# A change to a kernel

A Trainium2 kernel in raw Bass. Each change is traced through the code before it is run; then its result is given, and at the end why.

## The inputs

From the reference program:

~~~python
D_MODEL = 1024
BATCH = 1
SEQ = 256
DEPTH = 1
CTX_LEN = 256
GRID_W = 64
A_HEADS = 4
A_DK = 128
A_DV = 128
A_KW = A_HEADS * A_DK
A_VW = A_HEADS * A_DV
A_CHUNK = 64
B_GROUPS = 4
B_GW = 128
B_W = B_GROUPS * B_GW
B_CHUNK = 2 * GRID_W
D_FF = -(-8 * D_MODEL // (3 * 256)) * 256
N_MOD = 6
EPS = 1e-6
CTX_STATE_COLS = 2 * A_KW + A_VW
SPLIT_IDX = (A_KW, 2 * A_KW, 2 * A_KW + A_VW, 3 * A_KW + A_VW, 3 * A_KW + 2 * A_VW,
             3 * A_KW + 2 * A_VW + B_W, 3 * A_KW + 2 * A_VW + 2 * B_W,
             3 * A_KW + 2 * A_VW + 2 * B_W + D_MODEL)
IN_COLS = 3 * A_KW + 2 * A_VW + 2 * B_W + 2 * D_MODEL
DEPTH_2 = 2
N_MIXERS = 2
N_SB_LAYERS = (DEPTH_2 + 1) // 2
N_MLA_LAYERS = DEPTH_2 // 2
Q_BLOCK = 128
SB_HEADS = 16
SB_HEAD_DIM = D_MODEL // SB_HEADS
MLA_HEADS = 16
MLA_Q_LORA = 256
MLA_KV_LORA = 128
MLA_NOPE_DIM = 64
MLA_ROPE_DIM = 32
MLA_V_DIM = 64
ROPE_THETA = 10000.0
D_FF_2 = 2816
FFN_RESIDUAL_WEIGHT = 0.5
N_NORMS_PER_LAYER = 6
def setup_inputs(seed=0):
    out = dict(first_inputs(seed))
    for name, value in second_inputs(seed + 1).items():
        if name != "x":
            out[name + "_2"] = value
    return out
def setup_inputs(seed=0):
    import zlib
    import numpy as np
    out = dict(_drawn_inputs(seed))
    spreads = {}
    factors = {'ctx': 4.762,
     'c_ctx': 6.229,
     'b_mod': 3.159,
     'g_norm_a': 2.827,
     'ln_v_g': 5.714,
     'ln_v_b': 36.357,
     'b_s': 3.184,
     'mla_q_norm_2': 3.235}
    for name, (base, spread) in spreads.items():
        noise = np.random.default_rng([zlib.crc32(name.encode()), seed]).standard_normal(out[name].shape)
        drawn = base * np.exp(spread * noise) if base else spread * noise
        out[name] = __import__('jax').numpy.asarray(drawn.astype(out[name].dtype))
    for name, factor in factors.items():
        out[name] = (out[name] * factor).astype(out[name].dtype)
    return out
~~~

## The kernel

This version passes the check below. Parts that the changes do not touch are left out, as marked.

~~~python
from contextlib import ExitStack
import concourse.bass as bass
from concourse import mybir
F32 = mybir.dt.float32
F32R = mybir.dt.float32r
I32 = mybir.dt.int32
ALU = mybir.AluOpType
ACT = mybir.ActivationFunctionType
AX = mybir.AxisListType.X
P = 128
T = 256
D = 1024
KD = D // P
# ... lines 14 to 18 left out
UP = 44
FFN = {0: 0, 1: 1, 3: 2, 4: 3, 6: 4}
# ... lines 21 to 53 left out
    def sig(self, kind, *of):
        n = self.count[kind] = self.count.get(kind, 0) + 1
        assert self.value.setdefault((kind, *of), n) == n, (kind, of)
        return (self.sems.get(kind), 1)
    def at(self, kind, *of):
        return (self.sems[kind], self.value[kind, *of]) if self.known else (None, 0)
# ... lines 60 to 63 left out
class Ring:
    def __init__(self, tiles):
        self.tiles, self.i, self.place, self.free = tiles, 0, {}, {}
    def take(self, name, free):
        i, self.i = self.i, self.i + 1
        self.place[name] = i % len(self.tiles)
        self.free[i] = free
        return self.tiles[i % len(self.tiles)], self.free.get(i - len(self.tiles))
    def of(self, name):
        return self.tiles[self.place.get(name, 0)]
# ... lines 74 to 82 left out
    def wait_ge(self, sem, value):
        if sem is not None and self.met.get(sem.num, 0) < value:
            self.met[sem.num] = value
            self.eng.wait_ge(sem, value)
def build(nc, a, out):
    plan = weight_plan()
    chunk = {(kind, i): j for j, (kind, i, _) in enumerate(plan)}
    ctx = ExitStack()
    with ctx:
        base = [nc.sbuf_base]
        def at_(name, shape, off, dt=F32):
            return nc.alloc_sbuf_tensor_at(name, shape, dt, offset=off)
# ... lines 95 to 98 left out
        def sem(name):
            return ctx.enter_context(nc.semaphore(name))
# ... lines 101 to 103 left out
        SILH = fixed("SILH", 32, F32R, [P, 8, 4])
        MOD = fixed("MOD", 96, shape=[P, 48, 2])
        VEC = fixed("VEC", 64)
        LBV = fixed("LBV", 48)
# ... lines 108 to 110 left out
        X = fixed("X", 2048, shape=[P, 2, 1024])
        XF = at_("XF", [P, KD, T], x_at)
        GROW = [fixed(f"GROW{i}", 1024) for i in range(2)]
        slot_at = (base[0] + 31) // 32 * 32
# ... lines 115 to 123 left out
        RB = tmp("RB", 0, T, 2)
        SQ = tmp("SQ", 2, T, 3)
        ACC = tmp("ACC", 5, T, 2)
        TA = tmp("TA", 7, T, 2)
        SS = at_("SS", [P, 12, P], tmp_at)
        SL = tmp("SL", 0, T, 2)
        GG = tmp("GG", 2, T, 2)
        Y = tmp("Y", 4, 512, 2)
        RS = Ring([VEC[:, 16 + 2 * i:18 + 2 * i] for i in range(2)])
        RT = Ring([VEC[:, 20 + 2 * i:22 + 2 * i] for i in range(2)])
        PB = (base[0] + 31) // 32 * 32
        KB = 1024
        def ph(name, kb, shape, dt=F32):
            return at_(name, shape, PB + int(kb * KB), dt)
        BANK = Ring([ctx.enter_context(nc.psum_tensor(f"PS{i}", [P, 512], F32)) for i in range(8)])
        IDN = CST[:, C_ID:C_ID + 128]
        ONE = CST[:, C_ONE:C_ONE + 128]
        TRI = CST[:, C_TRI:C_TRI + 128]
        NEGM = CST[:, C_NEG:C_NEG + 128]
        EPSV = VEC[:, 60:61]
        PIV = VEC[:, 61:62]
        EPS4 = VEC[:, 62:63]
        FIRST = (4, 5, 6, 7, 0, 1, 2, 3)
# ... lines 147 to 152 stand in the diff
        HL = ph("HL", 8, [P, KD, T], F32R)
        HCH = ph("HCH", 16, [P, KD, T], F32R)
        HCL = ph("HCL", 24, [P, KD, T], F32R)
        FX = ph("FX", 32, [P, 8, T])
        FC = ph("FC", 40, [P, 8, T])
        VTX = ph("VTX", 48, [P, 2, 512])
        VTC = ph("VTC", 52, [P, 2, 512])
        Q = ph("Q", 56, [P, 4, T])
# ... lines 161 to 182 left out
        AH = ph("AH", 80, [P, 8, T], F32R)
        AL = ph("AL", 88, [P, 8, T], F32R)
# ... lines 185 to 193 left out
        XN = Ring([ph(f"XN{i}", 64 + 4 * i, [P, 1024]) for i in range(2)])
        TN = Ring([ph(f"TN{i}", 72 + 2 * i, [P, 512]) for i in range(2)])
# ... lines 196 to 201 left out
        QK = Ring([ph(f"QK{i}", 40 + 2 * i, [P, 2, T]) for i in range(2)])
        AB = Ring([ph(f"AB{i}", 60 + 1.5 * i, [P, 384]) for i in range(4)])
        LNB = Ring([ph(f"LNB{i}", 66 + 1.5 * i, [P, 384]) for i in range(4)])
        SPB = Ring([ph(f"SPB{i}", 72 + 1.5 * i, [P, 384]) for i in range(4)])
        AW = Ring([ph(f"AW{i}", 78 + 1.5 * i, [P, 384]) for i in range(4)])
        NU = at_("NU", [P, 2, P], PB + 57 * KB)
        RK = ph("RK", 58, [P, T])
        COS = ph("COS", 64, [P, T])
        SIN = ph("SIN", 65, [P, T])
        POS, ANG, NN, NM = (ph(n, 66 + i, [P, T], I32 if i == 0 else F32)
                            for i, n in enumerate(("POS", "ANG", "NN", "NM")))
        CQ = ph("CQ", 40, [P, 4, T])
        CH = ph("CH", 44, [P, 3, T], F32R)
        CL = ph("CL", 47, [P, 3, T], F32R)
        SQM = ph("SQM", 50, [P, 3, T])
        LM = ph("LM", 53, [P, 24])
        RL = ph("RL", 54, [P, T])
        RKM = ph("RKM", 55, [P, T])
        QF = ph("QF", 70, [P, 16, T])
        KF = ph("KF", 0, [P, 16, T])
        SW = Ring([ph(f"SW{i}", 56 + 4 * i, [P, 4, T]) for i in range(2)])
        SX = Ring([ph(f"SX{i}", 86 + 1.5 * i, [P, 384]) for i in range(5)])
# ... lines 224 to 230 stand in the diff
        OMLB = lambda i: LBV[:, 40 + i:41 + i]
        L = lambda i: LBV[:, 8 * i:8 * i + 8]
        def two(t):
            return t.rearrange("p (a b) -> p a b", a=2)
        def four(t):
            return t.rearrange("p (a b) -> p a b", a=4)
        def c16(t):
            return t[:, :, :].rearrange("p h (n c) -> p (h n) c", c=64)
# ... lines 239 to 244 left out
        sig, at = V.sig, V.at
# ... lines 246 to 248 left out
        s_mod = {i: sem(f"s_mod{i}") for i in FIRST}
        s_const, s_ctx, s_xf, s_out = sem("s_const"), sem("s_ctx"), sem("s_xf"), sem("s_out")
# ... lines 251 to 260 left out
        def after(name):
            return at(*name) if name else (None, 0)
        def bank(name, free):
            tile, before = BANK.take(name, free)
            return tile, after(before)
# ... lines 266 to 271 left out
        def pe_program(pe, e):
# ... lines 273 to 276 left out
            def pair(kind, i, name, free, xh, xl, ready):
                b, empty = bank(name, free)
                pe.wait_ge(*ready)
                pe.wait_ge(*empty)
                for t in range(2):
                    for k in range(KD):
                        w, wl, split = weights(kind, 2 * i + k // 4)
                        pe.wait_ge(*split)
                        c = slice(k % 4 * 256 + t * P, k % 4 * 256 + t * P + P)
                        m = three(b[:, t * T:(t + 1) * T], w[:, c], wl[:, c], xh[:, k, :], xl[:, k, :], k == 0,
                                  k == KD - 1)
                m.then_inc(*sig(*name))
                used[chunk[kind, 2 * i]] = used[chunk[kind, 2 * i + 1]] = name
            def by_k_step(k, group, xh, xl, ready):
                pe.wait_ge(*ready)
                for kind, i, name, free in group:
                    w, wl, split = weights(kind, 2 * i + k // 4)
                    pe.wait_ge(*split)
                    if k == 0:
                        b, empty = bank(name, free)
                        pe.wait_ge(*empty)
                    b = BANK.of(name)
                    for t in range(2):
                        o_ = b[:, t * T:(t + 1) * T]
                        c = slice(k % 4 * 256 + t * P, k % 4 * 256 + t * P + P)
                        e.matmul(o_, w[:, c], xh[:, k, :], start=(k == 0 and t == 0), stop=False, skip_group_check=True)
                        e.matmul(o_, w[:, c], xl[:, k, :], start=False, stop=False, skip_group_check=True)
                        m = e.matmul(o_, wl[:, c], xh[:, k, :], start=False, stop=(k == KD - 1), skip_group_check=True)
                    if k == KD - 1:
                        m.then_inc(*sig(*name))
                        used[chunk[kind, 2 * i]] = used[chunk[kind, 2 * i + 1]] = name
# ... lines 308 to 320 left out
            def turned_rows(out_, cols, c0, n):
                for z in range(n):
                    m = e.matmul(out_[:, z * P:(z + 1) * P], cols[:, c0 + z:c0 + z + 1].to_broadcast([P, P]), IDN,
                                 start=True, stop=True)
                return m
            def sums(nm):
                b, empty = bank(("st", nm), ("rb", nm))
                pe.wait_ge(*at(summed(nm), nm, 6))
                pe.wait_ge(*at("sq", nm, 7))
                pe.wait_ge(*empty)
                for src, z in ((ACC.of(("sq", nm, 0)), 0), (SQ.of(("sq", nm, 7)), 1)):
                    for t in range(2):
                        m = e.matmul(b[:, t:t + 1], src[:, t * P:(t + 1) * P], ONE[:, 0:1],
                                     start=(z == 0 and t == 0), stop=(z == 1), skip_group_check=True)
                m.then_inc(*sig("st", nm))
            def spread(nm):
                pe.wait_ge(*at("rt", nm))
                turned_rows(BANK.of(("st", nm)), RT.of(("rt", nm)), 0, 2).then_inc(*sig("sp", nm))
            rows = []
            def mods_finish():
                while rows:
                    i = rows.pop(0)
# ... lines 343 to 349 stand in the diff
                                     start=True, stop=True)
                    else:
                        for t in range(2):
                            m = e.matmul(b[:, 2 * t:2 * t + 2], mr[0:nr, t * P:(t + 1) * P],
                                         CST[0:nr, C_SEL:C_SEL + 2], start=True, stop=True)
                    m.then_inc(*sig("modt", i))
            def mod_first(i):
                b, empty = bank(("modp", i), ("mr", i))
                pe.wait_ge(s_mod[i], 16)
                pe.wait_ge(*empty)
# ... lines 360 to 365 stand in the diff
            def mods(*chunks):
                for i in chunks:
                    b, empty = bank(("modp", i), ("mr", i))
                    pe.wait_ge(*empty)
                    for k in range(KD):
                        w, wl, split = weights("mod", 2 * i + k // 4)
                        pe.wait_ge(*split)
                        c = slice(k % 4 * 256, k % 4 * 256 + 256)
                        e.matmul(b[0:4, 0:T], SILH[:, k, :], w[:, c], start=(k == 0), stop=False)
                        m = e.matmul(b[0:4, 0:T], SILH[:, k, :], wl[:, c], start=False, stop=(k == KD - 1))
                    m.then_inc(*sig("modp", i))
                    used[chunk["mod", 2 * i]] = used[chunk["mod", 2 * i + 1]] = ("modp", i)
                    mods_finish()
                    rows.append(i)
# ... lines 380 to 402 stand in the diff
            for c in range(2):
                pair("win", 6 + c, ("pl", "Q", c), ("plc", "Q", c), HH, HL, at("hl", 7))
            def plain(nm, c, i):
                pair("win", i, ("pl", nm, c), ("plc", nm, c), HH, HL, at("hl", 7))
                mods_finish()
            for z in range(4):
                b, empty = bank(("kc", z), ("kcc", z))
# ... lines 410 to 414 left out
            def vb_chunk(c):
                token_chunk("win", 8 + c, ("vb", c), ("vbc", c), HH, HL, at("hl", 7))
            def gla_scores(dr):
                b, empty = bank(("gs", dr), ("gsc", dr))
# ... lines 419 to 436 left out
            def gla_states(dr):
# ... lines 438 to 443 left out
                pe.wait_ge(*at("vc", 1, 1))
# ... lines 445 to 472 left out
            for dr in range(2):
                b, empty = bank(("s0", dr), ("s0c", dr))
                pe.wait_ge(*at("kcc", 3))
                pe.wait_ge(*at("vc", 1, 1))
# ... lines 477 to 538 left out
            for which, (kind, low) in enumerate((("wpa", "al"), ("wpb", "bl"))):
                xh, xl = AH[:, 4 * which:4 * which + 4, :], AL[:, 4 * which:4 * which + 4, :]
# ... lines 541 to 555 left out
            def turn(b, h, z):
                o_, empty = bank(("xt", b, h, z), ("tn", b, h, z))
                src = XN.of(("x", h)) if b == 0 else X[:, h, :]
# ... lines 559 to 722 left out
            group = [("mla", c, ("mp", c), ("cq", c)) for c in range(2)]
# ... lines 724 to 842 left out
        def act_program(ac, e):
            cursor = [0]
            def split(last):
                while cursor[0] <= min(last, len(plan) - 1):
                    j = cursor[0]
                    s, c = slot[j], plan[j][2]
                    ac.wait_ge(s_raw[s], 16 * (j // SLOTS + 1))
                    e.activation(WH[s][:, 0:c], RAW[s][:, 0:c], ACT.Copy).then_inc(*sig("hi", j))
                    cursor[0] += 1
            def split_to(kind, i):
                split(chunk[kind, 2 * i + 1] + 5)
            def rows_in(n):
                e.dma_start(GROW[n % 2][:, :], a["grow"][n:n + 1, :].to_broadcast([P, D])).then_inc(s_grow[n % 2], 16)
            def square(nm, k, src, *ready):
# ... lines 857 to 860 left out
                ac.wait_ge(*after(before))
                for r in ready:
                    ac.wait_ge(*r)
                e.activation(q[:, 0:T], src, ACT.Square).then_inc(*sig("sq", nm, k))
            def root(nm):
                rs, before = RS.take(("rs", nm), ("rt", nm))
                ac.wait_ge(*at("st", nm))
                ac.wait_ge(*after(before))
                e.activation(rs[:, :], BANK.of(("st", nm))[:, 0:2], ACT.Sqrt, bias=EPSV,
                             scale=1.0 / D).then_inc(*sig("rs", nm))
            def rows_kept(nm, last):
                rb, before = RB.take(("rb", nm), last)
                ac.wait_ge(*at("sp", nm))
                ac.wait_ge(*after(before))
                e.activation(rb[:, :], BANK.of(("st", nm))[:, 0:T], ACT.Copy).then_inc(*sig("rb", nm))
            def modulated(kind, col, which, dst, k0, k1, ready):
                for k in range(k0, k1):
                    ac.wait_ge(*at(kind + "t", k))
                    ac.wait_ge(*ready(k))
                    e.activation(dst[:, k, :], TA.of((kind + "t", k))[:, :], ACT.Identity,
                                 bias=MOD[:, col + k, which:which + 1]).then_inc(*sig(kind + "h", k))
            ac.wait_ge(*at("dve", "eps"))
            ac.wait_ge(*CONST)
            e.activation(SILC[:, :], SM[:, S_CC:S_CC + 16], ACT.Silu).then_inc(*sig("act", "silc"))
            c2 = SILC[:, :].rearrange("p (k c) -> p k c", c=2)
# ... lines 886 to 917 stand in the diff
                    e.activation(dst[:, :, c * 256:(c + 1) * 256], two(BANK.of(("vt", src, c))[:, :]),
                                 ACT.Copy).then_inc(*sig("vc", src, c))
                split_to("win", 4 + c)
            for i in range(3):
                e.dma_start(ROW[:, i, :], a["rows"][i:i + 1, :].to_broadcast([P, 512])).then_inc(s_row, 16)
            e.dma_start(WST[:, :, :], a["wst"]).then_inc(s_row, 16)
            ac.wait_ge(*at("hl", 7))
            e.dma_start(X[:, :, :], a["xt"]).then_inc(s_x, 16)
            e.preload_act_table_set("natural_log_exp_and_others")
            ac.wait_ge(*at("fm", 1, 7))
            ac.wait_ge(*at("hcl", 7))
            e.activation(Lc[:, :, :], FC[:, :, :], ACT.Ln).then_inc(*sig("act", "ln c"))
# ... lines 930 to 933 left out
            def plain(dst, nm, c, i, *ready):
# ... lines 935 to 937 left out
                e.activation(dst[:, 2 * c:2 * c + 2, :], two(BANK.of(("pl", nm, c))[:, :]),
                             ACT.Copy).then_inc(*sig("plc", nm, c))
                split_to("win", i)
            for c in range(2):
                plain(Q, "Q", c, 6 + c)
            for z in range(4):
                ac.wait_ge(*at("kc", z))
                e.activation(Kc[:, 2 * z:2 * z + 2, :], two(BANK.of(("kc", z))[:, :]),
                             ACT.Copy).then_inc(*sig("kcc", z))
            def vb_chunk(c):
                ac.wait_ge(*at("vb", c))
                e.activation(VB[:, :, c * 256:(c + 1) * 256], two(BANK.of(("vb", c))[:, :]),
                             ACT.Copy).then_inc(*sig("vbc", c))
                split_to("win", 8 + c)
            def gla_logs(dr):
                ac.wait_ge(*at("fm", 0, 7))
# ... lines 954 to 958 left out
                e.activation(LG[:, :, :], FX[:, 4 * dr:4 * dr + 4, :], ACT.Ln).then_inc(*sig("lg", dr))
# ... lines 960 to 978 left out
            def gla_scores(dr):
# ... lines 980 to 982 left out
                e.activation(SC[:, :, :], four(BANK.of(("gs", dr))[:, :]), ACT.Copy).then_inc(*sig("gsc", dr))
                for z in range(2):
# ... lines 985 to 987 left out
                    e.activation(KT[:, 2 * z:2 * z + 2, :], two(BANK.of(("kt", dr, z))[:, :]),
                                 ACT.Copy).then_inc(*sig("ktc", dr, z))
# ... lines 990 to 1026 left out
            e.activation(SG[:, :, :], OG[:, :, :], ACT.Sigmoid).then_inc(*sig("act", "sg"))
# ... lines 1028 to 1032 left out
            e.activation(AH[:, 0:4, :], O[:, :, :], ACT.Copy).then_inc(*sig("act", "ah"))
# ... lines 1034 to 1038 left out
            e.activation(AH[:, 4:8, :], GU[:, :, :], ACT.Copy).then_inc(*sig("act", "bh"))
# ... lines 1040 to 1042 left out
            e.activation(GA[:, :, :], GA[:, :, :], ACT.Sigmoid).then_inc(*sig("act", "ga"))
# ... lines 1044 to 1046 left out
            e.activation(GB[:, :, :], GB[:, :, :], ACT.Sigmoid).then_inc(*sig("act", "gb"))
            for which, kind in enumerate(("wpa", "wpb")):
                for c in range(2):
                    if which:
                        for t2 in range(2):
                            mt = 4 * c + 2 * t2
                            ac.wait_ge(*at("mgd", "s", c, t2))
                            e.activation(MH[:, mt:mt + 2, :], MG[:, mt:mt + 2, :],
                                         ACT.Copy).then_inc(*sig("mh", 2 * c + t2))
# ... lines 1056 to 1066 left out
            def root(b, h):
                sta = STA[:, 2 * b + h, :]
                ac.wait_ge(*(at("sq", b, h, 1) if b < 2 else at("rr", b, h, "sum")))
                s = sta[:, 0:1] if b < 2 else sta[:, 2:3]
                half = b in HALVED
                e.activation(sta[:, 3:4], s, ACT.Sqrt, bias=EPS4 if half else EPSV,
                             scale=(4.0 if half else 1.0) / D).then_inc(*sig("rq", b, h))
# ... lines 1074 to 1122 left out
            def ffn(v):
                e.preload_act_table_set("silu_and_others")
                c0 = chunk["up", UP * FFN[v]]
# ... lines 1126 to 1172 left out
            def heads_out(b, pr, done):
                ac.wait_ge(*done)
                e.activation(OH[:, pr, :], BANK.of((("sbo" if b == 2 else "mbo"), pr))[:, 0:T],
                             ACT.Copy).then_inc(*sig("oh", b, pr))
            for pr in range(10):
                if 1 <= pr <= 8:
                    hs = (2 * pr - 2, 2 * pr - 1)
                    for h in hs:
                        ab, before = AB.take(("ab", h), ("ln", h))
                        ac.wait_ge(*at("sbs", h))
                        ac.wait_ge(*after(before))
# ... lines 1184 to 1188 left out
                    for h in hs:
                        ln, before = LNB.take(("ln", h), ("sp_", h))
                        ac.wait_ge(*at("ab", h, 1))
                        ac.wait_ge(*after(before))
                        e.activation(ln[:, :], AB.of(("ab", h))[:, :], ACT.Ln, bias=ONE[:, 0:1]).then_inc(*sig("ln", h))
                if pr >= 2:
                    heads_out(2, pr - 2, at("sbo", 2 * pr - 3))
                if 1 <= pr <= 8:
                    for h in hs:
                        aw, before = AW.take(("aw", h), ("sbo", h))
                        ac.wait_ge(*at("sbm", h))
                        ac.wait_ge(*after(before))
# ... lines 1201 to 1209 left out
            for z in range(2):
                ac.wait_ge(*at("mp", z))
                e.activation(CQ[:, 2 * z:2 * z + 2, :], two(BANK.of(("mp", z))[:, :]), ACT.Copy).then_inc(*sig("cq", z))
# ... lines 1213 to 1223 left out
            e.activation(RL[:, :], BANK.of(("lm",))[:, 0:T], ACT.Copy).then_inc(*sig("act", "rl"))
            def k_rope(g):
                ac.wait_ge(*at("rot", 0))
                e.activation(KF[R4, 4 * g:4 * g + 4, :], CQ[R4, 3, :].unsqueeze(1).to_broadcast([32, 4, T]),
                             ACT.Copy).then_inc(*sig("kr", g))
            def q_kept(x):
                ac.wait_ge(*at("mq", x))
                e.activation(QF[0:96, 2 * x:2 * x + 2, :], two(BANK.of(("mq", x))[0:96, :]),
                             ACT.Copy).then_inc(*sig("qf", x))
# ... lines 1233 to 1246 left out
            for h in range(-3, 18):
# ... lines 1248 to 1258 left out
                if 0 <= x < 16:
# ... lines 1260 to 1262 left out
                    ac.wait_ge(*after(before))
# ... lines 1264 to 1267 left out
                if 0 <= h < 16:
                    pt, before = PT.take(("pt", h), ("mbo", h))
                    ac.wait_ge(*at("mt", h))
                    ac.wait_ge(*after(before))
                    e.activation(pt[:, :], BANK.of(("mt", h))[:, 0:384], ACT.Copy).then_inc(*sig("pt", h))
# ... lines 1273 to 1278 left out
        def dve_program(dv, e):
            cursor = [0]
            def split(last):
                while cursor[0] <= min(last, len(plan) - 1):
                    j = cursor[0]
                    s, c = slot[j], plan[j][2]
                    dv.wait_ge(*at("hi", j))
                    e.tensor_tensor(WL[s][:, 0:c], RAW[s][:, 0:c], WH[s][:, 0:c].bitcast(F32),
                                    ALU.subtract).then_inc(*sig("lo", j))
                    cursor[0] += 1
            def split_to(kind, i):
                split(chunk[kind, 2 * i + 1] + 5)
            def gather(nm, k):
                acc, q = ACC.of(("sq", nm, 0)), SQ.of(("sq", nm, k))
# ... lines 1293 to 1295 left out
                e.tensor_tensor(acc[:, :], acc[:, :], q[:, :], ALU.add).then_inc(*sig("sqa", nm, k))
            def invert(nm):
                rt, before = RT.take(("rt", nm), ("sp", nm))
                dv.wait_ge(*at("rs", nm))
                dv.wait_ge(*after(before))
                e.reciprocal(rt[:, :], RS.of(("rs", nm))[:, :]).then_inc(*sig("rt", nm))
            rows = []
            def mods_finish():
                while rows:
                    i = rows.pop(0)
                    dv.wait_ge(*at("modt", i))
                    b = BANK.of(("modt", i))
                    if i // 4 in (2, 5):
                        n, c = i // 4 // 3, slice(i % 4 * T, i % 4 * T + T)
                        dv.wait_ge(s_grow[n], 16)
                        e.tensor_tensor(GROW[n][:, c], b[:, 0:T], GROW[n][:, c], ALU.add).then_inc(*sig("mod", i))
                    else:
                        e.tensor_tensor(MOD[:, 2 * i:2 * i + 2, :], two(b[:, 0:4]),
                                        SM[:, S_BMOD + 2 * i:S_BMOD + 2 * i + 2].unsqueeze(2).to_broadcast([P, 2, 2]),
# ... lines 1315 to 1321 stand in the diff
                e.tensor_copy(mr[0:nr, :], BANK.of(("modp", i))[0:nr, 0:T]).then_inc(*sig("mr", i))
                rows.append(i)
            def mods(*chunks):
                for i in chunks:
                    mod_rows(i)
                    split_to("mod", i)
            def scale_of(name, dst, gcol, mcol, which):
                e.tensor_scalar(VEC[:, dst:dst + 8], MOD[:, mcol:mcol + 8, which], 1.0, None,
                                ALU.add).then_inc(*sig("dve", name + "+"))
                dv.wait_ge(*at("dve", name + "+"))
                e.tensor_tensor(VEC[:, dst:dst + 8], VEC[:, dst:dst + 8], SM[:, gcol:gcol + 8],
                                ALU.mult).then_inc(*sig("dve", name))
            def modulated(kind, src, rb, av, col, which, dh, dl, k0, k1):
                low, high, first = kind + "l", kind + "h", kind + "t"
                def scaled(k):
                    ta, before = TA.take((first, k), (low, k))
                    dv.wait_ge(*after(before))
                    e.scalar_tensor_tensor(ta[:, :], src[:, k, :], VEC[:, av + k:av + k + 1], rb[:, 0:T], ALU.mult,
                                           ALU.mult).then_inc(*sig(first, k))
                scaled(k0)
                for k in range(k0, k1):
                    if k + 1 < k1:
                        scaled(k + 1)
                    dv.wait_ge(*at(high, k))
                    dv.wait_ge(*at(first, k))
                    e.scalar_tensor_tensor(dl[:, k, :], TA.of((first, k))[:, :], MOD[:, col + k, which:which + 1],
                                           dh[:, k, :].bitcast(F32), ALU.add, ALU.subtract).then_inc(*sig(low, k))
            e.memset(EPSV, EPS)
            e.memset(EPS4, 4 * EPS)
            e.memset(PIV, 1.5707963267948966).then_inc(*sig("dve", "eps"))
            dv.wait_ge(*CONST)
# ... lines 1353 to 1385 stand in the diff
            e.tensor_tensor(L(1), g0, L(0), ALU.subtract)
            e.tensor_tensor(L(2), g1, L(0), ALU.subtract).then_inc(*sig("dve", "lb", 1))
            dv.wait_ge(*at("act", "lb e"))
            e.tensor_tensor(L(0), L(1), L(2), ALU.add).then_inc(*sig("dve", "lb", 2))
            dv.wait_ge(*at("dve", "lb", 2))
            e.reciprocal(L(3), L(0)).then_inc(*sig("dve", "lb", 3))
            dv.wait_ge(*at("dve", "lb", 3))
# ... lines 1393 to 1409 stand in the diff
            e.tensor_scalar(FC[:, :, :], FC[:, :, :], -1.0, 1.0, ALU.mult, ALU.add).then_inc(*sig("dve", "kc"))
            for i in range(8):
                e.tensor_tensor_scan(Pc[:, i, :], ONE[:, 0:1].to_broadcast([P, T]), Lc[:, i, :], 0.0, ALU.mult,
                                     ALU.add).then_inc(*sig("dve", "pcs", i))
            for i in range(4):
                dv.wait_ge(*at("dve", "pcs", i))
                e.tensor_scalar(Pc[:, i, :], Pc[:, i, :], -1.0, Pc[:, i, T - 1:T], ALU.mult,
                                ALU.add).then_inc(*sig("dve", "pcr", i))
            dv.wait_ge(*at("dve", "pcs", 7))
            e.tensor_tensor(Pc[:, 4:8, :], Pc[:, 4:8, :], Lc[:, 4:8, :], ALU.subtract).then_inc(*sig("dve", "pcr", 4))
            for z in range(2):
                dv.wait_ge(*at("pce", z))
                dv.wait_ge(*at("dve", "kc"))
                e.tensor_tensor(Pc[:, 4 * z:4 * z + 4, :], Pc[:, 4 * z:4 * z + 4, :], FC[:, 4 * z:4 * z + 4, :],
                                ALU.mult).then_inc(*sig("cx", z))
            def plain(i):
                mods_finish()
                split_to("win", i)
# ... lines 1428 to 1433 left out
            def gla_sums(dr):
                F = FX[:, 4 * dr:4 * dr + 4, :]
                dv.wait_ge(*at("lg", dr))
                e.tensor_scalar(F, F, -1.0, 1.0, ALU.mult, ALU.add).then_inc(*sig("dve", "k1", dr))
# ... lines 1438 to 1440 left out
                for h in range(4):
                    e.tensor_tensor_scan(PF[:, h, :], RM[:, :], LG[:, h, :], 0.0, ALU.mult,
                                         ALU.add).then_inc(*sig("pf", dr, h))
                dv.wait_ge(*at("pf", dr, 3))
                e.tensor_scalar(HV, c16(PF)[:, :, 63], 0.5, None, ALU.mult).then_inc(*sig("dve", "hv", dr))
                if dr:
                    e.tensor_tensor(LG[:, :, :], PF[:, :, :], LG[:, :, :], ALU.subtract).then_inc(*sig("dve", "lgb"))
                    dv.wait_ge(*at("dve", "lgb"))
                dv.wait_ge(*at("dve", "hv", dr))
                e.tensor_tensor(c16(DD), c16(LG if dr else PF), bc(HV), ALU.subtract).then_inc(*sig("dd", dr, 0))
# ... lines 1451 to 1460 left out
            def gla_decays(dr):
                F = FX[:, 4 * dr:4 * dr + 4, :]
                e.tensor_tensor(c16(DD), bc(c16(PF)[:, :, 63]), c16(LG if dr else PF),
                                ALU.subtract).then_inc(*sig("dd", dr, 1))
# ... lines 1465 to 1473 left out
            def gla_states(dr):
# ... lines 1475 to 1480 left out
                for z, n in enumerate([0, 1, 2] if dr == 0 else [3, 2, 1]):
                    for h in range(4):
# ... lines 1483 to 1486 left out
                        e.scalar_tensor_tensor(SS[:, 3 * h + z, :], prev, AV[:, 4 * h + n:4 * h + n + 1], b[:, c:c + P],
                                               ALU.mult, ALU.add).then_inc(*sig("ss", dr, z, h))
            def gla_out(dr):
                dv.wait_ge(*at("go", dr))
                for z in range(2):
# ... lines 1492 to 1495 left out
                    else:
                        dv.wait_ge(*at("o", 0, z))
                        e.tensor_tensor(v, v, s, ALU.add).then_inc(*sig("o", 1, z))
# ... lines 1499 to 1548 left out
            for t in range(2):
                e.tensor_scalar(GV[:, t, :], GV[:, t, :], ST[:, 12 + 2 * t:13 + 2 * t], ST[:, 18 + t:19 + t],
                                ALU.subtract, ALU.mult).then_inc(*sig("dve", "lnv", t, 0))
# ... lines 1552 to 1721 left out
            def ffn(v):
                c0 = chunk["up", UP * FFN[v]]
# ... lines 1724 to 1771 left out
            for pr in range(10):
# ... lines 1773 to 1781 left out
                if pr < 8:
                    qk, before = QK.take(("qk", pr), ("sbs", 2 * pr + 1))
                    b, rb = BANK.of(("sqk", pr)), RK
# ... lines 1785 to 1789 left out
                    e.tensor_tensor(qk[:, 1, :], b[:, T:2 * T], rb[:, :], ALU.mult).then_inc(*sig("qk", pr, 1))
# ... lines 1791 to 1798 left out
            def rotate(x):
                n = 4 if x else 1
                dst = QF[R4, 4 * x - 4:4 * x, :] if x else CQ[R4, 3:4, :]
                sw, before = SW.take(("shf", x), ("rot", x))
                dv.wait_ge(*(at("qf", 2 * x - 1) if x else at("dve", "kr")))
                dv.wait_ge(*after(before))
                e.stream_shuffle(sw[R4, 0:n, :], dst, swap).then_inc(*sig("shf", x))
# ... lines 1806 to 1810 left out
            def rotations_end():
                while late:
                    x = late.pop(0)
                    n = 4 if x else 1
                    dst = QF[R4, 4 * x - 4:4 * x, :] if x else CQ[R4, 3:4, :]
                    dv.wait_ge(*at("rsn", x))
                    dv.wait_ge(*at("rcs", x))
                    e.tensor_tensor(dst, dst, SW.of(("shf", x))[R4, 0:n, :], ALU.add).then_inc(*sig("rot", x))
# ... lines 1819 to 1824 left out
            for t in range(3):
                dv.wait_ge(*at("ch", t))
                e.scalar_tensor_tensor(CL[:, t, :], CQ[:, t, :], SM[:, S_QN + t:S_QN + t + 1],
                                       CH[:, t, :].bitcast(F32), ALU.mult, ALU.subtract).then_inc(*sig("cl", t))
# ... lines 1829 to 1858 left out
            for h in range(-3, 18):
# ... lines 1860 to 1869 left out
                if 0 <= x < 16:
# ... lines 1871 to 1873 left out
                    dv.wait_ge(*after(before))
# ... lines 1875 to 1893 left out
        def pool_program(po, e):
            def gather(nm):
                acc = ACC.of(("sq", nm, 0))
                for k in range(1, 7):
# ... lines 1898 to 1900 left out
                    e.tensor_tensor(acc[:, :], acc[:, :], SQ.of(("sq", nm, k))[:, :],
                                    ALU.add).then_inc(*sig("sqb", nm, k))
# ... lines 1903 to 1906 left out
            for dr in range(2):
                s = 1 if dr == 0 else -1
                po.wait_ge(*at("gsc", dr))
                for z, p0 in enumerate((0, 64)):
                    causal(SC[p0:p0 + 64, :, :].rearrange("p h (a b) -> p (h a) b", a=2), s, [[0, 8], [s, 64]],
                           ALU.is_ge).then_inc(*sig("gm", dr, z))
            for pr in range(1, 9):
                for h in (2 * pr - 2, 2 * pr - 1):
                    po.wait_ge(*at("sp_", h))
                    for z, o in enumerate((0, 256)):
                        causal(SPB.of(("sp_", h))[:, o:o + P], 1, [[1, P]], ALU.is_gt).then_inc(*sig("spm", h, z))
                for h in (2 * pr - 2, 2 * pr - 1):
                    po.wait_ge(*at("aw", h))
                    for z, o in enumerate((0, 256)):
                        causal(AW.of(("aw", h))[:, o:o + P], 1, [[1, P]], ALU.is_gt).then_inc(*sig("awm", h, z))
            for x in range(5):
                n = 4 if x else 1
                dst = QF[R4, 4 * x - 4:4 * x, :] if x else CQ[R4, 3:4, :]
                po.wait_ge(*at("shf", x))
                po.wait_ge(*at("act", "cos"))
                e.tensor_tensor(dst, dst, COS[R4, :].unsqueeze(1).to_broadcast([32, n, T]),
                                ALU.mult).then_inc(*sig("rcs", x))
# ... lines 1929 to 1941 stand in the diff
                    sp.wait_ge(*at("modp", FIRST[j - 2]))
                n = PARTS.get(kind, 2)
                src = a[kind][i // n][:, i % n * cols:(i % n + 1) * cols]
                e.dma_start(RAW[slot[j]][:, 0:cols], src).then_inc(s_raw[slot[j]], 16)
            for h in range(2):
                sp.wait_ge(*at("x", 7, h, 1))
                e.dma_start(out[:, h, :], X[:, h, :]).then_inc(s_out, 16)
# ... lines 1949 to 1954 left out
        for ring in RINGS:
# ... lines 1956 to 1958 left out
def kernel(**inputs):
# ... lines 1960 to 1972 left out
    def rows(w):
# ... lines 1974 to 1978 left out
    win = g["w_in"][0]
# ... lines 1980 to 1982 left out
    win = np.concatenate(parts, axis=1)
# ... lines 1984 to 2041 left out
~~~

## The check

Each version is built for the chip and then run in the instruction-level simulator with its race detector on. The run must end, and the outputs must be finite and agree with the reference within bounds. A version can fail by a data race, a semaphore race, a deadlock, NaN or inf, wrong values, a read of memory that it has not written, or a refusal by the build. The simulator fills memory that was never written with NaN and refuses most reads of bytes that still belong to an earlier tile.

## Change 1, to the kernel above

~~~diff
--- before.py
+++ after.py
@@ -147,6 +147,9 @@
         MC = {i: at_(f"MC{i}", [P, 2048], slot_at + 8192 * z) for z, i in enumerate(FIRST)}
         XC = ph("XC", 80, [P, KD, T])
         MR = Ring([at_(f"MR{i}", [4, T], tmp_at + 9216 + 1024 * i) for i in range(2)])
+        SPLIT = (5, 7, 0, 1, 2, 3)
+        MH_ = Ring([ph(f"MCH{i}", 32 + 8 * i, [P, 2048], F32R) for i in range(2)])
+        ML_ = {i: at_(f"MCL{i}", [P, 2048], slot_at + 8192 * z, F32R) for z, i in enumerate(FIRST)}
         ROW = ph("ROW", 72, [P, 3, 512])
         WST = ph("WST", 78, [P, 4, P])
         HH = ph("HH", 0, [P, KD, T], F32R)
@@ -224,7 +227,7 @@
         PT = Ring([at_(f"PT{i}", [P, 384], tmp_at + 1536 * i) for i in range(3)])
         MX = Ring([ph(f"MX{i}", 94 + 0.125 * i, [P, 8]) for i in range(6)])
         KD_ = at_("KD_", [P, 4, T], x_at + 12288)
-        RINGS = (RT, RS, RB, SQ, ACC, TA, MR, BANK, QK, AB, LNB, SPB, AW, SW, SX, PT, MX, SL, GG, Y, XN, TN)
+        RINGS = (RT, RS, RB, SQ, ACC, TA, MR, MH_, BANK, QK, AB, LNB, SPB, AW, SW, SX, PT, MX, SL, GG, Y, XN, TN)
         R4 = slice(64, 96)
         MSC = 1.0 / 96 ** 0.5
         LB = lambda i: LBV[:, 32 + i:33 + i]
@@ -343,7 +346,7 @@
                     b, empty = bank(("modt", i), ("mod", i))
                     pe.wait_ge(*at("mr", i))
                     pe.wait_ge(*empty)
-                    nr = 4 if i >= 8 else 2
+                    nr = 4 if i >= 8 or i in SPLIT else 2
                     mr = MR.of(("mr", i))
                     if i // 4 in (2, 5):
                         m = e.matmul(b[:, 0:T], CST[0:nr, C_SEL:C_SEL + 1].to_broadcast([nr, P]), mr[0:nr, :],
@@ -360,6 +363,17 @@
                 for k in range(KD):
                     m = e.matmul(b[0:2, 0:T], SILC[:, 2 * k:2 * k + 2], MC[i][:, k * 256:k * 256 + 256],
                                  start=(k == 0), stop=(k == KD - 1))
+                m.then_inc(*sig("modp", i))
+                mods_finish()
+                rows.append(i)
+            def mod_split(i):
+                b, empty = bank(("modp", i), ("mr", i))
+                pe.wait_ge(*empty)
+                for k in range(KD):
+                    pe.wait_ge(*at("ml_", i, k // 4))
+                    c = slice(k * 256, k * 256 + 256)
+                    e.matmul(b[0:4, 0:T], SILH[:, k, :], MH_.of(("mh_", i))[:, c], start=(k == 0), stop=False)
+                    m = e.matmul(b[0:4, 0:T], SILH[:, k, :], ML_[i][:, c], start=False, stop=(k == KD - 1))
                 m.then_inc(*sig("modp", i))
                 mods_finish()
                 rows.append(i)
@@ -380,23 +394,25 @@
             pe.wait_ge(*CONST)
             pe.wait_ge(*at("dve", "silc low"))
             mod_first(4)
-            mod_first(5)
+            sums("nx")
+            mod_split(5)
             mod_first(6)
-            sums("nx")
-            mod_first(7)
             spread("nx")
-            mod_first(0)
-            mod_first(1)
+            for i in (7, 0, 1, 2, 3):
+                mod_split(i)
+            mods_finish()
+            def gates(src, c):
+                xh, xl, low = ((HH, HL, "hl"), (HCH, HCL, "hcl"))[src]
+                pair("win", c, ("fg", src, c), ("fs", src, c), xh, xl, at(low, 7))
+            group = [("win", c, ("fg", 0, c), ("fs", 0, c)) for c in range(2)]
+            for k in range(KD):
+                by_k_step(k, group, HH, HL, at("hl", k))
+            gates(0, 2)
             sums("nc")
-            mod_first(2)
+            gates(0, 3)
             spread("nc")
-            mod_first(3)
-            mods_finish()
-            for c0, n in ((0, 2), (2, 1), (3, 1)):
-                for src, (xh, xl, low) in enumerate(((HH, HL, "hl"), (HCH, HCL, "hcl"))):
-                    group = [("win", c0 + z, ("fg", src, c0 + z), ("fs", src, c0 + z)) for z in range(n)]
-                    for k in range(KD):
-                        by_k_step(k, group, xh, xl, at(low, k))
+            for c in range(4):
+                gates(1, c)
             for c in range(2):
                 token_chunk("win", 4 + c, ("vt", 0, c), ("vc", 0, c), HH, HL, at("hl", 7))
                 token_chunk("win", 4 + c, ("vt", 1, c), ("vc", 1, c), HCH, HCL, at("hcl", 7))
@@ -886,32 +902,49 @@
             ac.wait_ge(*at("act", "silc"))
             e.activation(SILH[:, :, 0:2], c2, ACT.Copy).then_inc(*sig("act", "silc high"))
             e.preload_act_table_set("sqrt_and_others")
-            rows_in(0)
             for k in range(KD):
                 square("nx", k, XF[:, k, :], (s_xf, 16))
+            def mod_split(i):
+                mh, before = MH_.take(("mh_", i), ("modp", i))
+                ac.wait_ge(s_mod[i], 16)
+                ac.wait_ge(*after(before))
+                for z in range(2):
+                    c = slice(z * 1024, z * 1024 + 1024)
+                    e.activation(mh[:, c], MC[i][:, c], ACT.Copy).then_inc(*sig("mh_", i, z))
+            mod_split(5)
             root("nx")
+            mod_split(7)
             rows_kept("nx", ("hl", 7))
+            for i in (0, 1, 2, 3):
+                mod_split(i)
+                if i == 2:
+                    modulated("h", 0, 0, HH, 0, 2, lambda k: at("mod", 0))
+            split(0)
+            modulated("h", 0, 0, HH, 2, 4, lambda k: at("mod", 1))
+            split(3)
+            modulated("h", 0, 0, HH, 4, 6, lambda k: at("mod", 2))
+            modulated("h", 0, 0, HH, 6, 8, lambda k: at("mod", 3))
+            split(5)
             for k in range(KD):
                 square("nc", k, XC[:, k, :], (s_ctx, 16))
-            modulated("h", 0, 0, HH, 0, 2, lambda k: at("mod", 0))
-            root("nc")
-            modulated("h", 0, 0, HH, 2, 4, lambda k: at("mod", 1))
-            rows_kept("nc", ("hcl", 7))
-            split(1)
-            modulated("h", 0, 0, HH, 4, 6, lambda k: at("mod", 2))
-            split(3)
-            modulated("h", 0, 0, HH, 6, 8, lambda k: at("mod", 3))
-            modulated("hc", 0, 1, HCH, 0, 8, lambda k: at("mod", 3))
+            rows_in(0)
             ac.wait_ge(*at("dve", "lb", 1))
             e.activation(LBV[:, 8:24], LBV[:, 8:24], ACT.Exp).then_inc(*sig("act", "lb e"))
-            split(5)
-            for c0, n in ((0, 2), (2, 1), (3, 1)):
-                for src, dst in enumerate((FX, FC)):
-                    for c in range(c0, c0 + n):
-                        ac.wait_ge(*at("fg", src, c))
-                        e.activation(dst[:, 2 * c:2 * c + 2, :], two(BANK.of(("fg", src, c))[:, :]),
-                                     ACT.Sigmoid).then_inc(*sig("fs", src, c))
-                split_to("win", c0 + n - 1)
+            split(7)
+            def gates(src, c):
+                ac.wait_ge(*at("fg", src, c))
+                e.activation((FX, FC)[src][:, 2 * c:2 * c + 2, :], two(BANK.of(("fg", src, c))[:, :]),
+                             ACT.Sigmoid).then_inc(*sig("fs", src, c))
+            gates(0, 0)
+            gates(0, 1)
+            root("nc")
+            gates(0, 2)
+            rows_kept("nc", ("hcl", 7))
+            gates(0, 3)
+            modulated("hc", 0, 1, HCH, 0, 8, lambda k: at("mod", 3))
+            for c in range(4):
+                gates(1, c)
+                split_to("win", c)
             for c in range(2):
                 for src, dst in enumerate((VTX, VTC)):
                     ac.wait_ge(*at("vt", src, c))
@@ -1315,7 +1348,7 @@
                                         ALU.add).then_inc(*sig("mod", i))
             def mod_rows(i):
                 mods_finish()
-                nr = 4 if i >= 8 else 2
+                nr = 4 if i >= 8 or i in SPLIT else 2
                 mr, before = MR.take(("mr", i), ("modt", i))
                 dv.wait_ge(*at("modp", i))
                 dv.wait_ge(*after(before))
@@ -1353,33 +1386,43 @@
             dv.wait_ge(*at("act", "silc high"))
             e.tensor_tensor(SILH[:, :, 2:4], SILC[:, :].rearrange("p (k c) -> p k c", c=2),
                             SILH[:, :, 0:2].bitcast(F32), ALU.subtract).then_inc(*sig("dve", "silc low"))
-            mod_rows(4)
+            def mod_split(i):
+                for z in range(2):
+                    c = slice(z * 1024, z * 1024 + 1024)
+                    dv.wait_ge(*at("mh_", i, z))
+                    e.tensor_tensor(ML_[i][:, c], MC[i][:, c], MH_.of(("mh_", i))[:, c].bitcast(F32),
+                                    ALU.subtract).then_inc(*sig("ml_", i, z))
             for k in range(1, 7):
                 gather("nx", k)
+            mod_split(5)
+            mod_rows(4)
             mod_rows(5)
+            mod_split(7)
             mod_rows(6)
             invert("nx")
+            mod_split(0)
             mod_rows(7)
+            mod_split(1)
             mod_rows(0)
             dv.wait_ge(*at("mod", 7))
             scale_of("va", 0, S_GMIX, 8, 0)
+            mod_split(2)
             mod_rows(1)
             dv.wait_ge(*at("rb", "nx"))
             dv.wait_ge(*at("dve", "va"))
             modulated("h", XF, RB.of(("rb", "nx")), 0, 0, 0, HH, HL, 0, 2)
-            invert("nc")
+            mod_split(3)
+            split(0)
             mod_rows(2)
             modulated("h", XF, RB.of(("rb", "nx")), 0, 0, 0, HH, HL, 2, 4)
-            split(1)
             mod_rows(3)
+            split(2)
             modulated("h", XF, RB.of(("rb", "nx")), 0, 0, 0, HH, HL, 4, 6)
             mods_finish()
             split(3)
             modulated("h", XF, RB.of(("rb", "nx")), 0, 0, 0, HH, HL, 6, 8)
             scale_of("vc", 8, S_GMIX, 8, 1)
-            dv.wait_ge(*at("rb", "nc"))
-            dv.wait_ge(*at("dve", "vc"))
-            modulated("hc", XC, RB.of(("rb", "nc")), 8, 0, 1, HCH, HCL, 0, 8)
+            split(5)
             g0, g1 = SM[:, S_LBG:S_LBG + 8], SM[:, S_LBG + 8:S_LBG + 16]
             e.tensor_tensor(L(0), g0, g1, ALU.max).then_inc(*sig("dve", "lb", 0))
             dv.wait_ge(*at("dve", "lb", 0))
@@ -1393,17 +1436,24 @@
             e.tensor_tensor(L(4), L(1), L(3), ALU.mult).then_inc(*sig("dve", "lb", 4))
             dv.wait_ge(*at("dve", "lb", 4))
             e.tensor_scalar(L(5), L(4), -1.0, 1.0, ALU.mult, ALU.add).then_inc(*sig("dve", "lb", 5))
-            split(5)
+            split(7)
+            def gates(src, c):
+                dv.wait_ge(*at("fs", src, c))
+                dst = (FX, FC)[src]
+                for t in range(2):
+                    i = 2 * c + t
+                    e.tensor_scalar(dst[:, i, :], dst[:, i, :], OMLB(i), LB(i), ALU.mult,
+                                    ALU.add).then_inc(*sig("fm", src, i))
+            invert("nc")
+            dv.wait_ge(*at("rb", "nc"))
+            dv.wait_ge(*at("dve", "vc"))
+            modulated("hc", XC, RB.of(("rb", "nc")), 8, 0, 1, HCH, HCL, 0, 8)
             dv.wait_ge(*at("dve", "lb", 5))
-            for c0, n in ((0, 2), (2, 1), (3, 1)):
-                for src, dst in enumerate((FX, FC)):
-                    for c in range(c0, c0 + n):
-                        dv.wait_ge(*at("fs", src, c))
-                        for t in range(2):
-                            i = 2 * c + t
-                            e.tensor_scalar(dst[:, i, :], dst[:, i, :], OMLB(i), LB(i), ALU.mult,
-                                            ALU.add).then_inc(*sig("fm", src, i))
-                split_to("win", c0 + n - 1)
+            for c in range(4):
+                gates(0, c)
+            for c in range(4):
+                gates(1, c)
+                split_to("win", c)
             for c in range(2):
                 split_to("win", 4 + c)
             dv.wait_ge(*at("act", "ln c"))
@@ -1929,13 +1979,12 @@
         def sp_program(sp, e):
             e.dma_start(SM[:, :], a["small"]).then_inc(s_const, 16)
             e.dma_start(CST[:, :], a["cst"]).then_inc(s_const, 16)
-            for z, i in enumerate(FIRST):
-                if z == 1:
-                    e.dma_start(XF[:, :, :], a["xf"]).then_inc(s_xf, 16)
-                if z == 4:
-                    e.dma_start(XC[:, :, :], a["ctx"]).then_inc(s_ctx, 16)
+            e.dma_start(XF[:, :, :], a["xf"]).then_inc(s_xf, 16)
+            for i in FIRST:
                 e.dma_start(MC[i][:, :], a["mod"][i]).then_inc(s_mod[i], 16)
             for j, (kind, i, cols) in enumerate(plan):
+                if j == 4:
+                    e.dma_start(XC[:, :, :], a["ctx"]).then_inc(s_ctx, 16)
                 if j >= SLOTS:
                     sp.wait_ge(*at(*used[j - SLOTS]))
                 elif j >= 2:
~~~

### Trace

1. The hunks, in order.
- Buffers: `MH_`, two F32R tiles at ph 32 and 40; `ML_`, F32R, at the addresses of `MC`; `SPLIT`. `MH_` joins `RINGS`.
- PE: `nr` is 4 for `SPLIT`; new `mod_split`; new order of mods, `sums`, `spread` and gates, with all of source 0 before source 1.
- ACT: `mh_` copies, moved `split` calls, squares, `rows_in(0)`, `root`, and gates.
- DVE: `ml_` subtractions, `nr`, moved `split`, `invert("nc")`, "hc", and gates.
- SP: XF first, then eight MC loads; XC at `j == 4`.

2. Does `MH_` fit? Each tile is 2048*4 = 8192 B, so ph 32–40 and 40–48. That is exactly FX and FC. HH to HCL end at 32, ROW starts at 72 and XC at 80. The first FX write is ACT Sigmoid after `at("fg", 0, 0)`. PE raises this after every `mod_split` matmul, and the Trainium skill's TensorE page says matmuls complete in program order. DVE's reads of `MH_` come before `ml_`, which PE waited for. The overlay is ordered.

3. Ring trips. ACT takes 5→tile 0, 7→tile 1, 0→tile 0 after `("modp", 5)`, 1→tile 1 after modp 7, 2→tile 0 after modp 0, and 3→tile 1 after modp 1. PE and DVE find the tile by name through `of`. modp i implies both `ml_` halves, so no DVE read is outstanding at reuse.

4. Is the in-place `ML_[i] = MC[i] - MH_` safe? ACT reads half z of MC and raises `mh_`; DVE waits for this and then overwrites that half elementwise. ACT waited for `s_mod[i]`. PE reads columns k*256: k 0–3 lie in half 0 and k 4–7 in half 1, matching `at("ml_", i, k // 4)`. Chunks 4 and 6 stay fp32 and unsplit, and `mod_first` reads them after `s_mod`. Both new matmul operands were written as F32R. SILH is complete at `("dve", "silc low")`, which PE waits for first.

5. Values. SILH columns 0:2 are high and 2:4 low, so the four PSUM rows sum to (hi+lo)(hi+lo). `mr[0:4]` fits MR `[4, T]`, and the selector over four rows is what chunks i >= 8 use. Both PE and DVE changed `nr`, so no row is read unwritten.

6. Banks, counted by take: modp4 0, st nx 1, modp5 2, modt4 3, modp6 4, modt5 5, modp7 6, modt6 7. Then modp0 0 (mr4), modt7 1 (rb nx), modp1 2 (mr5), modt0 3 (mod4), modp2 4 (mr6), modt1 5 (mod5), modp3 6 (mr7), modt2 7 (mod6), modt3 0 (mr0). Gates: fg00 1 (mod7), fg01 2 (mr1), fg02 3 (mod0), st nc 4 (mr2), fg03 5 (mod1), fg10 6 (mr3), fg11 7 (mod2), fg12 0 (mod3), fg13 1 (fs00). Each release comes from work that precedes the need. In particular, modt7 needs `rb nx`: ACT copies it after `mod_split(7)` and spread nx, and PE issued the spread before modp7.

7. Is there a cycle in the first stage? DVE: gather, ml5, mr4, mod4, mr5, ml7, mod5, mr6, `invert`. rs nx needs st nx, raised before modp5. spread nx needs rt nx, which needs mr6 and so modp6; PE issues modp6 earlier, and modt5 also. Then ml0 needs mh0 (modp5); ml1 needs modp7; mr0 follows modt7 and modp0; ml2 follows modp0. This closes.

8. Middle stage. PE issues modp1, modt0, modp2, modt1, then needs ml3. DVE reaches ml3 after `modulated` 0–2, which needs "hh". ACT gives this after `mod_split(2)` and mod 0, and DVE computes mod 0 inside `mod_rows(1)`. ACT copies chunk 3 after that, with modp1 done. Both engines then do `split(0)`. ACT's k 2–3 needs mod 1 from `mod_rows(2)`; k 4–5 needs mod 2 from `mod_rows(3)`; DVE's `split(2)` before k 4 needs hi 2, which ACT raises before its k 4. The orders agree.

9. The slots are the serious question. `used` keeps the last reader, so win 0's entries j = 0, 1 are now held until fg(1,0), while gates(0,3) needs j = 6, 7. Eight slots must be live; with six, SP would wait for fg(1,0) and the kernel would hang. SLOTS and the RAW/WH/WL layout are left out. Space alone: ph ends at 96 KiB, x and GROW take 16 KiB, tmp at least 11 KiB and constants about 4 KiB, leaving roughly 81 KiB of 208. Three separate 4 KiB tiles per slot would allow six.

10. Step 9's three-tile assumption is tested against the waits. SP refills RAW only after `used[j - SLOTS]`, not after `lo`, as a WL sharing RAW's bytes would require. Then a slot is 8192 B, exactly an MC tile. `elif j >= 2: modp FIRST[j-2]` pairs entry j with MC tile j-2 for j = 2..9, with two slots past the 64 KiB. That is ten slots, 80 KiB, which fits. All printed waits agree with ten, though it remains an inference. Under it `split(7)` needs no slot reuse, and writes to WH or WL in tile j-2 follow `s_raw`, hence modp, hence every reader of MC and ML_. Moving `split` earlier therefore exposes no new overlap.

11. Late stage. ACT: `split(5)`, squares nc (XC is issued at j = 4, after modp 4 and 5), exp after lb 1, `split(7)`, gates(0,0), gates(0,1), root nc. DVE passes lb 1 after `split(5)`, then `split(7)`, then `invert("nc")`. PE: fg02, st nc, fg03, spread nc. Root needs st nc; `invert` needs rs nc; `spread` needs rt nc; `rows_kept` needs it after fg02. DVE does "hc" before gates 0, while ACT reaches "hc" after fs03, which needs only PE. No FX consumer blocks PE here. PE then waits for `hcl` 7, and fg13's bank needs only fs00. DVE's gates 1 follow the same `split_to` order as ACT; split 8 falls after fg(1,1) on both.

12. Counters. `fm` now runs source 0 as 1–8 and source 1 as 9–16; `at` derives the values, and (1,7) is still last. `mh_` is raised only by ACT and `ml_` only by DVE. Root nc after Sigmoid changes table sets; this kernel already runs Exp after the sqrt preload with no preload of its own, so table loads are placed without it.

13. Weighing: no fault is found in the printed lines. The riskiest new access is the DVE overwrite of MC by `ML_`, closed by `dv.wait_ge(*at("mh_", i, z))` and the PE wait on `ml_`. The residual risk is the unseen slot count, where fewer than eight would deadlock, but the SP waits point to ten. The forecast is a pass.

Verdict before the run: it passes the check (chance of passing: 85 in 100).

### Result

The version passed the check. It also gave the right result on a Trainium2 chip.

## Why change 1 passed

A near version deadlocked:

~~~text
DeadlockException: Deadlock detected!
simulate(): machine quiescent with 42 timeline(s) still parked — deadlock:
  core 0 I-11432: parked on SemWait { wait: SyncWait { sync_type: semaphore, id: 168, ant_name: Some("s_mh_"), wait_mode: sem_ge_imm, wait_value: Some(9), wait_reg: None }, receive_overhead_ns: 7 }
  core 0 I-14128: parked on SemWait { wait: SyncWait { sync_type: semaphore, id: 167, ant_name: Some("s_sq"), wait_mode: sem_ge_imm, wait_value: Some(10), wait_reg: None }, receive_overhead_ns: 35 }
[cut]
~~~

From that version to this one:

~~~diff
--- before.py
+++ after.py
@@ -918,5 +918,5 @@
             for i in (0, 1, 2, 3):
                 mod_split(i)
-                if i == 1:
+                if i == 2:
                     modulated("h", 0, 0, HH, 0, 2, lambda k: at("mod", 0))
             split(0)
~~~

The place most easily broken is where ACT interleaves `modulated("h", 0, 0, HH, 0, 2, ...)` with its copies. That call first waits for `ht` 0, which DVE raises in its own `modulated`, and then for `at("mod", 0)`, which DVE raises in `mods_finish` inside `mod_rows(1)`. In DVE's order `mod_split(2)` precedes `mod_rows(1)`, and its first wait is `at("mh_", 2, 0)`. ACT must therefore copy chunk 2 before it stops for `ht` 0. `if i == 2:` ensures this.

With `if i == 1:` ACT waits for DVE while DVE waits for ACT's copy of chunk 2. The message fits: chunks 5, 7, 0 and 1 raise `s_mh_` to 8, so the wait for 9 is `("mh_", 2, 0)`. The wait of `s_sq` for 10 is likely `("sq", "nc", 1)`: eight "nx" squares come first, and the "nc" squares stand behind the blocked ACT call.

Chunk 3 need not come earlier: DVE's `mod_split(3)` stands after its own `modulated` for 0 to 2. The deciding rule comes from the code: each engine's program is served in order, and the waits between two programs must form no cycle.

The trace in hindsight. The forecast was right. Step 8 decided it: it placed ACT's first `modulated` after `mod_split(2)`, and `mod` 0 inside `mod_rows(1)`, which is the order the near version breaks. It did not spell out that DVE's `mod_split(2)` stands before `mod_rows(1)`, nor that ACT meets the `ht` wait first. The bank list of step 6 and the counts of steps 11 and 12 recount correctly. Steps 9 and 10 rested on left-out lines: ten slots and the sharing of bytes by RAW, WH and WL were inferred. The pass settles that the slots do not hang the kernel, but not their number or layout.

To carry over. When per-chunk copies on one engine are interleaved with work that waits for a second engine, list both programs side by side and check that every copy the second engine waits for before its signal is issued ahead of the first engine's wait.
